# A change to a kernel

A Trainium2 kernel in raw Bass. Each change is traced through the code before it is run; then its result is given, and at the end why.

## The inputs

From the reference program:

~~~python
D_MODEL = 1024
BATCH = 1
SEQ = 128
DEPTH = 2
DEC_BATCH = 1
DEC_SEQ = 512
PAST_LEN = 128
GRID_W = 64
WIN_H = 8
WIN_W = 16
H_A = 8
HD_A = 64
A_WIDTH = H_A * HD_A
H_B = 4
HD_B = 128
B_WIDTH = H_B * HD_B
D_FF = 2816
N_MOD = 9
CHUNK = 128
Q_BLOCK = 128
ROPE_THETA = 10000.0
EPS = 1e-6
IN_COLS = 3 * A_WIDTH + 4 * B_WIDTH + 4 * H_B + 2 * D_MODEL
kernel_name = "hybrid_natten_mlstm_diffusion_step"
_drawn_inputs = setup_inputs
def setup_inputs(seed: int = 0) -> dict:
    key = jax.random.key(seed)
    ks = jax.random.split(key, 32)
    nrm = lambda k, shape, s=1.0: jax.random.normal(k, shape, jnp.float32) * s
    b_gates = jnp.concatenate([
        nrm(ks[24], (DEPTH, H_B), 0.1),
        3.0 + nrm(ks[25], (DEPTH, H_B), 0.5),
        nrm(ks[26], (DEPTH, H_B), 0.1),
        3.0 + nrm(ks[27], (DEPTH, H_B), 0.5)], axis=-1)
    return {
        "x_prompt": nrm(ks[0], (BATCH, SEQ, D_MODEL)),
        "x_sample": nrm(ks[1], (DEC_BATCH, DEC_SEQ, D_MODEL)),
        "cache_k": nrm(ks[2], (DEC_BATCH, DEPTH, PAST_LEN, H_A, HD_A)),
        "cache_v": nrm(ks[3], (DEC_BATCH, DEPTH, PAST_LEN, H_A, HD_A)),
        "state_C": nrm(ks[4], (DEC_BATCH, DEPTH, 2, H_B, HD_B, HD_B), 0.1),
        "state_n": nrm(ks[5], (DEC_BATCH, DEPTH, 2, H_B, HD_B), 0.3),
        "state_m": nrm(ks[6], (DEC_BATCH, DEPTH, 2, H_B), 0.5),
        "c": nrm(ks[7], (DEC_BATCH, D_MODEL)),
        "c_ctx": nrm(ks[8], (D_MODEL,)),
        "w_ada": nrm(ks[9], (DEPTH, D_MODEL, N_MOD * D_MODEL), D_MODEL ** -0.5),
        "b_ada": nrm(ks[10], (DEPTH, N_MOD * D_MODEL), 0.02),
        "g_norm": 1.0 + nrm(ks[11], (DEPTH, 3, D_MODEL), 0.05),
        "w_up1": nrm(ks[12], (DEPTH, D_MODEL, 2 * D_FF), D_MODEL ** -0.5),
        "w_dn1": nrm(ks[13], (DEPTH, D_FF, D_MODEL), D_FF ** -0.5),
        "w_in": nrm(ks[14], (DEPTH, D_MODEL, IN_COLS), D_MODEL ** -0.5),
        "b_gates": b_gates,
        "g_qn": 1.0 + nrm(ks[15], (DEPTH, HD_A), 0.05),
        "g_kn": 1.0 + nrm(ks[16], (DEPTH, HD_A), 0.05),
        "rpb": nrm(ks[17], (DEPTH, H_A, 2 * WIN_H - 1, 2 * WIN_W - 1), 0.1),
        "g_hn": 1.0 + nrm(ks[18], (DEPTH, B_WIDTH), 0.05),
        "w_pa": nrm(ks[19], (DEPTH, A_WIDTH, D_MODEL), A_WIDTH ** -0.5),
        "w_pb": nrm(ks[20], (DEPTH, B_WIDTH, D_MODEL), B_WIDTH ** -0.5),
        "w_o": nrm(ks[21], (DEPTH, D_MODEL, D_MODEL), D_MODEL ** -0.5),
        "w_up2": nrm(ks[22], (DEPTH, D_MODEL, 2 * D_FF), D_MODEL ** -0.5),
        "w_dn2": nrm(ks[23], (DEPTH, D_FF, D_MODEL), D_FF ** -0.5),
    }
def setup_inputs(seed=0):
    import zlib
    import numpy as np
    out = dict(_drawn_inputs(seed))
    spreads = {}
    factors = {'state_C': 4.77, 'state_n': 4.484, 'state_m': 8.0, 'g_qn': 8.0, 'rpb': 8.0, 'g_hn': 4.675}
    for name, (base, spread) in spreads.items():
        noise = np.random.default_rng([zlib.crc32(name.encode()), seed]).standard_normal(out[name].shape)
        drawn = base * np.exp(spread * noise) if base else spread * noise
        out[name] = __import__('jax').numpy.asarray(drawn.astype(out[name].dtype))
    for name, factor in factors.items():
        out[name] = (out[name] * factor).astype(out[name].dtype)
    return out
~~~

## The kernel

This version passes the check below. Parts that the changes do not touch are left out, as marked.

~~~python
from contextlib import ExitStack
import concourse.bass as bass
from concourse import mybir
F32 = mybir.dt.float32
F32R = mybir.dt.float32r
ACT = mybir.ActivationFunctionType
ALU = mybir.AluOpType
AX_X = mybir.AxisListType.X
P = 128
D_MODEL = 1024
KT = D_MODEL // P
DEPTH = 2
GRID_W = 64
NLAT = 512
NCTX = 128
NTOK = NLAT + NCTX
ROWS = NLAT // GRID_W
H_A, HD_A = 8, 64
H_B, HD_B = 4, 128
D_FF = 2816
N_MOD = 9
EPS = 1e-6
T1 = 384
T2 = NTOK - T1
R1 = T1 // GRID_W
CH = NTOK // P
LCH = NLAT // P
FF_PARTS = (8, 8, 6)
assert sum(FF_PARTS) * P == D_FF
VW = HD_B + 1
ROWP = 36
FROW = 64
QB_KEY = (0, 64, 192, 256)
QB_KIND = (0, 1, 1, 2)
WIN = 256
NUNIT = H_A * CH
C_ID, C_BO, C_ON, C_ROT, C_MASK, C_RESET = 0, 128, 256, 384, 512, 768
C_EPS = C_RESET + NTOK
C_ONE = C_EPS + 1
N_CONST = C_ONE + 1
P_GQK, P_GHN, P_BG, P_M0 = 0, 2, 6, 7
N_PAR = 8
ROW_STEPS, ROW_ABS, ROW_M = 18, 1, 8
NUM_FWD, NUM_BWD = 9, 10
NUM_STEPS = H_B * (NUM_FWD + NUM_BWD)
JOBS = N_MOD // 3
JOB_W = 3 * D_MODEL
JOB_PARTS = JOB_W // 1024
JOB_T = JOB_W // P
FFN_PAIRS = D_FF // P + 3 * KT // 2
INA_PAIRS, INB_PAIRS, OB_PAIRS, Y_PAIRS, O_PAIRS = 6, 6, 2, 2 * KT, KT // 2
MIX_PAIRS = INA_PAIRS + INB_PAIRS + OB_PAIRS + Y_PAIRS + O_PAIRS
PAIRS = 2 * FFN_PAIRS + MIX_PAIRS
SPLITS = (PAIRS + 1, PAIRS)
BUF = PAIRS // 2
X_UPD = 2 * 3 * KT + KT
X_IN = 16
H_TILES = 4 * KT
def build(nc, io):
    with ExitStack() as ctx:
        def sb(name, shape, dt=F32):
            return ctx.enter_context(nc.sbuf_tensor(name, shape, dt))
        def sem(name):
            return ctx.enter_context(nc.semaphore(name))
        x = sb("x", [P, KT, NTOK])
        h_hi = sb("h_hi", [P, KT, NTOK], F32R)
        h_lo = sb("h_lo", [P, KT, NTOK], F32R)
# ... lines 68 to 73 left out
        const = sb("const", [P, N_CONST])
        par = sb("par", [P, N_PAR])
# ... lines 76 to 81 left out
        small = sb("small", [P, 80])
        eps = const[:, C_EPS:C_EPS + 1]
        def area(at, *shape):
            n = 1
            for s in shape:
                n *= s
            a = pool[:, at:at + n]
            if len(shape) == 2:
                return a.rearrange("p (a b) -> p a b", b=shape[1])
            if len(shape) == 3:
                return a.rearrange("p (a b c) -> p a b c", b=shape[1], c=shape[2])
            return a
# ... lines 94 to 97 left out
        qkv = area(0, 12, NTOK)
        att = area(8 * NTOK, CH, H_A * HD_A)
        v_tok = area(7680, 8, 512)
        cache_v, cache_k = area(11776, 512), area(12288, 4, P)
        bias = area(12800, 6, 384)
        s_neg, p_att, p_t = area(15104, 2, 384), area(15872, 2, 384), area(16640, 2, 384)
        qsq, qrs = area(15104, 2, NTOK), area(16384, 1024)
        wt, st, hnum = area(5120, NTOK), area(5760, NTOK), area(6400, CH, VW)
        c_out = area(7045, 2, VW)
        v_aug = area(7680, CH, H_B, VW)
        k_tok = area(10260, CH, 512)
        cos, sin = area(10260, NTOK), area(10900, NLAT)
        hb = area(12820, CH, 512)
        num, kw = area(15380, CH, VW), area(16025, CH, P)
        col = area(16665, 4, CH * ROWP)
        row_gate, row_m_rel = area(17408, NTOK), area(18048, NTOK)
# ... lines 114 to 116 left out
        c_seq = [area(17408, LCH, VW), area(18688, LCH, VW)]
        hsq = area(10260, CH, 512)
        ob_sig, y = area(0, H_B, NTOK), area(2560, KT, NTOK)
        br_sig, ty = area(7680, 2, NTOK), area(8960, 2, NTOK)
        hbt = area(10260, 2, 512)
        ident, one = const[:, C_ID:C_ID + P], const[:, C_ONE:C_ONE + 1]
        head_ones, mean_ones = const[:, C_BO:C_BO + P], const[:, C_ON:C_ON + P]
        rot = const[:, C_ROT:C_ROT + P]
        mask = const[:, C_MASK:C_MASK + 2 * P].rearrange("p (a b) -> p a b", b=P)
        reset = const[:, C_RESET:C_RESET + NTOK]
        mprev, dec = small[:, 0:8], small[:, 8:48].rearrange("p (a b) -> p a b", b=CH)
        hss, den = small[:, 48:68], small[:, 68:73]
        gcols = col.rearrange("p k (c r) -> p k c r", r=ROWP)
        bank = [ctx.enter_context(nc.psum_tensor(f"pair{b}", [P, 3, 512], F32)) for b in range(2)]
        m1 = ctx.enter_context(nc.psum_tensor("m1", [P, 512], F32))
        m2 = ctx.enter_context(nc.psum_tensor("m2", [P, 512], F32))
        pa, pb = bank
        def piece1(b):
            return bank[b][:, 0:2, 0:T1]
        def piece2(b):
            return bank[b][:, 2, :].rearrange("p (a b) -> p a b", b=T2)
        def by_column(ap):
            return ap.rearrange("p (c r) -> p r c", r=ROWS)
        def by_row(ap):
            return ap.rearrange("p (r c) -> p r c", c=GRID_W)
# ... lines 142 to 149 left out
        taken = [sem("taken0"), sem("taken1")]
# ... lines 151 to 153 left out
        first_dv, first_pe = sem("first_dv"), sem("first_pe")
        ada_step = sem("ada_step")
        acc_zeroed, ada_summed, mods = sem("acc_zeroed"), sem("ada_summed"), sem("mods")
        sq_ready, ssum_step, ms_done = sem("sq_ready"), sem("ssum_step"), sem("ms_done")
        ln_done, rstd_ready = sem("ln_done"), sem("rstd_ready")
        h_scaled, h_hi_ready, h_lo_ready = (sem(s) for s in ("h_scaled", "h_hi_ready", "h_lo_ready"))
        cache_in = sem("cache_in")
        silu_done, g_hi_ready, g_lo_ready = (sem(s) for s in ("silu_done", "g_hi_ready", "g_lo_ready"))
        gate_taken = sem("gate_taken")
        qsq_ready, qss_done, qln_done, qrs_ready, qk_normed = (sem(s) for s in ("qsq_ready", "qss_done", "qln_done", "qrs_ready", "qk_normed"))
        vt_done, vt_taken = sem("vt_done"), sem("vt_taken")
        bias_in = [sem("bias_in0"), sem("bias_in1")]
        s_done, s_taken, p_ready, pt_done, pt_taken = (sem(s) for s in ("s_done", "s_taken", "p_ready", "pt_done", "pt_taken"))
        pv_done, rinv_ready, att_ready = sem("pv_done"), sem("rinv_ready"), sem("att_ready")
        at_done, at_hi, at_lo = sem("at_done"), sem("at_hi"), sem("at_lo")
        kv_out, rope_in = sem("kv_out"), sem("rope_in")
        gq = sem("gq")
# ... lines 171 to 184 left out
        INA = FFN_PAIRS
        INB = INA + INA_PAIRS
        OB = INB + INB_PAIRS
        YS = OB + OB_PAIRS
        OS = YS + Y_PAIRS
        F2 = OS + O_PAIRS
        def fills(l, pair):
            return l * BUF + pair // 2 + 1
        def filled(l, pair):
            return l * PAIRS + pair + 2
        def ada_steps(l, j):
            return l * (JOBS * KT) + (j + 1) * KT
        def row_of(n):
            return 32 * (n % 2) + n // 2
        def steps_before(l, n):
            return l * NUM_STEPS + (n // 2) * (NUM_FWD + NUM_BWD) + (n % 2) * NUM_FWD
        def at_views(dst, c):
            src = pa[:, c % 2, :]
            if c == LCH:
                return src.rearrange("p (f t) -> p f t", f=4), dst[:, 0:4, NLAT:NTOK]
            w = GRID_W // LCH
            return (src.rearrange("p (f c r) -> p f c r", f=4, r=ROWS),
                    dst[:, 0:4, 0:NLAT].rearrange("p f (r c) -> p f c r", r=ROWS)[:, :, c * w:(c + 1) * w, :])
        settled = sem("settled")
        def settle(eng):
            eng.sem_inc(settled, 1)
        block = ctx.enter_context(nc.Block())
        @block.sync
        def _(sp):
            for s in range(2):
                sp.sem_inc(raw_free[s], 1)
            def load(s, l, use, src):
                sp.wait_ge(raw_free[s], l * SPLITS[s] + use + 1)
                sp.dma_start(w_raw[:, s, 0:src.shape[-1]], src).then_inc(landed[s], 16)
            def stream(l, pairs, use, src):
                with sp.Fori(0, pairs) as i:
                    for s in range(2):
                        load(s, l, use[s] + i, src[l, bass.ds(i * 2 + s, 1), :, :].rearrange("a p n -> p (a n)"))
            def ada(n, at):
                for j in range(JOB_PARTS):
                    sp.wait_ge(ada_step, n * JOB_PARTS + (j + 1))
                    sp.dma_start(ada_w[:, j:j + 1, :], io["w_ada"][bass.ds(at, 1), :, j * 1024:(j + 1) * 1024]
                                 .rearrange("a p n -> p a n")).then_inc(ada_in[j], 16)
            def ffn(l, use, up, dn, dn_last, jobs):
                for f, n in enumerate(FF_PARTS):
                    first = sum(FF_PARTS[:f])
                    part, before = up[:, 2 * first:2 * (first + n)], [u + first + 4 * f for u in use]
                    if f < len(jobs):
                        with sp.Fori(0, KT) as i:
                            for s in range(2):
                                load(s, l, before[s] + i, part[l, bass.ds(i * 2 + s, 1), :, :]
                                     .rearrange("a p n -> p (a n)"))
                            ada(i + ada_steps(l, jobs[f]), i + (l * (JOBS * KT) + jobs[f] * KT))
                    else:
                        stream(l, n, before, part)
                    src = dn[:, f * KT:(f + 1) * KT] if f < 2 else dn_last
                    stream(l, KT // 2, [u + first + n + 4 * f for u in use], src)
# ... lines 242 to 289 left out
            def split_lo(s, l, n):
                po.wait_ge(hi_ready[s], l * SPLITS[s] + n + 1)
                nc.gpsimd.tensor_tensor(w_lo[:, s, :], w_raw[:, s, :], w_hi[:, s, :].bitcast(F32),
                                        ALU.subtract).then_inc(lo_ready[s], 1)
                po.wait_ge(lo_ready[s], l * SPLITS[s] + n + 1)
                po.sem_inc(raw_free[s], 1)
# ... lines 296 to 346 left out
        def _(ac):
# ... lines 348 to 356 left out
            def split_hi(s, l, n):
                ac.wait_ge(strip_done[s], l * SPLITS[s] + n + 1)
                ac.wait_ge(landed[s], (l * SPLITS[s] + n) * 16 + 16)
                nc.scalar.activation(w_hi[:, s, :], w_raw[:, s, :], ACT.Copy).then_inc(hi_ready[s], 1)
            def squares(n, done, pair):
                for k in (2 * pair, 2 * pair + 1):
                    if done is not None:
                        ac.wait_ge(x_upd, done + (k + 1))
                    if k >= 3:
                        ac.wait_ge(ssum_step, n * (KT - 1) + (k - 2))
                    nc.scalar.activation(sq[:, k % 2, :] if k else ssum, x[:, k, :], ACT.Square).then_inc(sq_ready, 1)
            def norm(l, i):
                n = l * 3 + i
                ac.wait_ge(ms_done, n + 1)
                nc.scalar.activation(rstd[:, 0:T1], m1[:, 0:T1], ACT.Ln, bias=eps).then_inc(ln_done, 1)
                nc.scalar.activation(rstd[:, T1:NTOK], m2[:, 0:T2], ACT.Ln, bias=eps).then_inc(ln_done, 1)
                ac.wait_ge(ln_done, n * 2 + 2)
                nc.scalar.activation(rstd, rstd, ACT.Exp, scale=-0.5).then_inc(rstd_ready, 1)
                for k in range(KT):
                    ac.wait_ge(h_scaled, n * KT + (k + 1))
                    for g, cols in ((0, slice(0, NLAT)), (1, slice(NLAT, NTOK))):
                        ins = nc.scalar.activation(h_hi[:, k, cols], hx[:, k % 2, cols], ACT.Identity,
                                                   bias=mod[:, 3 * i * KT + k, g:g + 1])
                    ins.then_inc(h_hi_ready, 1)
            def last_pairs(l, at, n, done, next_splits=True):
                for i in range(KT // 2):
                    if i < KT // 2 - 1 or next_splits:
                        for s in range(2):
                            split_hi(s, l, at[s] + i)
                    squares(n, done, i)
            def ffn(l, base, split, j, last):
                for f, n in enumerate(FF_PARTS):
                    first = sum(FF_PARTS[:f])
                    at = base + first + 4 * f
                    with ac.Fori(0, n // 2) as q:
                        for b in range(2):
                            for s in range(2):
                                split_hi(s, l, q * 2 + (at + b + 1 + (split if s == 0 else 0)))
                            ac.wait_ge(strip_done[1], q * 2 + filled(l, at + b))
                            nc.scalar.activation(sg[:, b, 0:T1], bank[b][:, 0, 0:T1], ACT.Silu)
                            nc.scalar.activation(sg[:, b, T1:NTOK], bank[b][:, 2, 0:T2], ACT.Silu)\
                                .then_inc(silu_done, 1)
                            ac.wait_ge(taken[b], q + (fills(l, at + b) + 1))
                            nc.scalar.activation(g_hi[:, bass.ds(q * 2 + b, 1), :],
                                                 gt[:, b:b + 1, :], ACT.Copy).then_inc(g_hi_ready, 1)
                    at += n
                    if f < 2:
                        with ac.Fori(0, KT // 2) as i:
                            for s in range(2):
                                split_hi(s, l, i + (at + 1 + (split if s == 0 else 0)))
                    else:
                        last_pairs(l, (at + 1 + split, at + 1), l * 3 + 1 + 2 * j,
                                   l * X_UPD + X_IN + (2, 6)[j] * KT, not last)
            def q_rs(l, t):
                nc.scalar.activation(qrs[:, 0:NLAT], m1[:], ACT.Ln, bias=eps).then_inc(qln_done, 1)
                nc.scalar.activation(qrs[:, NLAT:NTOK], m2[:, 0:NCTX], ACT.Ln, bias=eps).then_inc(qln_done, 1)
                ac.wait_ge(qln_done, (l * 8 + t) * 2 + 2)
                nc.scalar.activation(qrs[:, 0:NTOK], qrs[:, 0:NTOK], ACT.Exp, scale=-0.5).then_inc(qrs_ready, 1)
            ac.wait_ge(x_upd, X_IN)
            for p in range(KT // 2):
                squares(0, None, p)
            with ac.Fori(0, DEPTH) as l:
                ac.wait_ge(x_upd, l * X_UPD + X_IN)
                ac.dma_start(par[:], io["par"][bass.ds(l, 1)].rearrange("a p n -> p (a n)")).then_inc(par_in, 16)
                for s in range(2):
                    split_hi(s, l, 0)
                norm(l, 0)
                ffn(l, F1, 0, 0, False)
                norm(l, 1)
                ac.wait_ge(mods, l * (3 * JOBS) + 9)
                ac.dma_start(cache_v, io["cache_v"][bass.ds(l, 1)].rearrange("a p n -> p (a n)")).then_inc(cache_in, 16)
                ac.dma_start(cache_k, io["cache_k"][bass.ds(l, 1)].rearrange("a p f n -> p (a f) n")).then_inc(cache_in, 16)
                with ac.Fori(0, INA_PAIRS) as i:
                    for s in range(2):
                        split_hi(s, l, i + (INA + 1))
                split_hi(0, l, INB + 1)
                for t in range(8):
                    n = l * 8 + t
                    ac.wait_ge(taken[(t // 2) % 2], fills(l, INA + t // 2) + 1)
                    if t >= 2:
                        ac.wait_ge(qss_done, n - 1)
                    nc.scalar.activation(qsq[:, t % 2, :], qkv[:, t, :], ACT.Square).then_inc(qsq_ready, 1)
                    if t >= 1:
                        ac.wait_ge(qss_done, n)
                        ac.wait_ge(qk_normed, n - 1) if t >= 2 else None
                        q_rs(l, t - 1)
                ac.wait_ge(qss_done, l * 8 + 8)
                ac.wait_ge(qk_normed, l * 8 + 7)
                q_rs(l, 7)
                for i in range(8):
                    ac.wait_ge(vt_done, l * 8 + i + 1)
                    nc.scalar.activation(v_tok[:, i, :], (pa if i % 2 == 0 else pb)[:, 2, :], ACT.Copy)\
                        .then_inc(vt_taken, 1)
                for u in range(NUNIT + 1):
                    n = l * NUNIT + u
# ... lines 452 to 475 left out
                ac.wait_ge(row_step, l * ROW_STEPS + ROW_ABS)
                nc.scalar.activation(row_exp[fr, :], row_exp[fr, :], ACT.Exp, scale=-1.0).then_inc(row_act, 1)
                ac.wait_ge(row_act, l * 2 + 1)
                nc.scalar.activation(row_exp[fr, :], row_exp[fr, :], ACT.Ln, bias=1.0).then_inc(row_act, 1)
                for c in range(CH):
                    ac.wait_ge(va_done, l * CH + c + 1)
                    nc.scalar.activation(v_aug[:, c, :, 0:HD_B], (pb[:, 1, :], pb[:, 2, :])[c % 2]
                                         .rearrange("p (h d) -> p h d", h=H_B), ACT.Copy).then_inc(va_taken, 1)
                ac.wait_ge(cols_done, l * 2 + 2)
                nc.scalar.activation(col[:, 0, :], m1[:, 0:180], ACT.Copy).then_inc(cols_ready, 1)
                nc.scalar.activation(col[:, 1, :], m1[:, 180:360], ACT.Exp).then_inc(cols_ready, 1)
                nc.scalar.activation(small[:, 8:48], m1[:, 360:400], ACT.Exp).then_inc(cols_ready, 1)
                nc.scalar.activation(col[:, 2, :], m2[:, 0:180], ACT.Exp).then_inc(cols_ready, 1)
                nc.scalar.activation(col[:, 3, :], m2[:, 180:360], ACT.Exp, scale=-1.0).then_inc(cols_ready, 1)
                ac.wait_ge(cols_ready, l * 5 + 5)
                for n in range(2 * H_B):
# ... lines 492 to 531 left out
        def _(pe):
            def passes(s, k, t, out1, out2, xh, xl, begin, end, shared=False):
                w = slice(k * P, (k + 1) * P)
                for j, (a, b) in enumerate(((w_hi, xh), (w_hi, xl), (w_lo, xh))):
                    first, last = begin and j == 0, end and j == 2
                    nc.tensor.matmul(out1, a[:, s, w], b[:, t, 0:T1], start=first, stop=last)
                    mm = nc.tensor.matmul(out2, a[:, s, w], b[:, t, T1:NTOK], start=first and not (shared and s == 1),
                                          stop=last and not (shared and s == 0))
                return mm
            def strip(s, l, n, out1, out2, xh, xl, tiles):
                pe.wait_ge(lo_ready[s], l * SPLITS[s] + n + 1)
                for k, t in enumerate(tiles):
                    mm = passes(s, k, t, out1, out2, xh, xl, k == 0, k == len(tiles) - 1)
                mm.then_inc(strip_done[s], 1)
            def pair(l, at, pos, xh, xl, tiles, ready=None, extra=0, q=0, tiles1=None):
                b = at % 2
                pe.wait_ge(taken[b], q + fills(l, at))
                out = [(bank[b][:, s, 0:T1], bank[b][:, 2, s * T2:(s + 1) * T2]) for s in range(2)]
                before = [q * 2 + (at + (extra if s == 0 else 0)) for s in range(2)]
                if ready is None:
                    for s in range(2):
                        strip(s, l, before[s], *out[s], xh, xl, tiles1 if s and tiles1 else tiles)
                    return
                for s in range(2):
                    pe.wait_ge(lo_ready[s], l * SPLITS[s] + before[s] + 1)
                for k in tiles:
                    pe.wait_ge(h_lo_ready, ready + (k + 1))
                    for s in range(2):
                        mm = passes(s, k, k, *out[s], xh, xl, k == 0, k == len(tiles) - 1, True)
                        if k == len(tiles) - 1:
                            mm.then_inc(strip_done[s], 1)
            def pairs(l, at, count, xh, xl, tiles, ready=None, extra=0):
                settle(pe)
                if ready is not None:
                    for b in range(2):
                        pair(l, at + b, b, xh, xl, tiles, None if b else ready, extra)
                with pe.Fori(0 if ready is None else 1, count // 2) as q:
                    for b in range(2):
                        pair(l, at + b, b, xh, xl, tiles, None, extra, q)
            def norm(l, i):
                n = l * 3 + i
                pe.wait_ge(ssum_step, n * (KT - 1) + (KT - 1))
                nc.tensor.matmul(m1[:, 0:T1], mean_ones, ssum[:, 0:T1], start=True, stop=True)
                nc.tensor.matmul(m2[:, 0:T2], mean_ones, ssum[:, T1:NTOK], start=True, stop=True).then_inc(ms_done, 1)
            def modulation(job):
                pe.wait_ge(ada_step, job * (KT * JOB_PARTS) + (KT * JOB_PARTS + JOB_PARTS))
                settle(pe)
                sum_partitions(JOB_T)
            def sum_partitions(tiles):
                for t in range(tiles):
                    for g in range(2):
                        mm = nc.tensor.matmul(m1[:, 2 * t + g:2 * t + g + 1], ada_acc[:, g, t * P:(t + 1) * P], one,
                                              start=True, stop=True)
                mm.then_inc(ada_summed, 1)
            def ffn(l, base, extra, j, jobs):
                for f, n in enumerate(FF_PARTS):
                    at = base + sum(FF_PARTS[:f]) + 4 * f
                    pairs(l, at, n, h_hi, h_lo, range(KT), None if f else l * H_TILES + (0, 3 * KT)[j], extra)
                    pe.wait_ge(g_lo_ready, (l * 2 + j) * (D_FF // P) + sum(FF_PARTS[:f + 1]) + 2)
                    pairs(l, at + n, KT // 2, g_hi, g_lo, range(n), None, extra)
                    if f < len(jobs):
                        if f:
                            pe.wait_ge(mods, l * (3 * JOBS) + 3 * jobs[f] + 3)
                        modulation(l * JOBS + (jobs[f] + 1))
# ... lines 596 to 608 left out
            with pe.Fori(0, DEPTH) as l:
                pe.wait_ge(mods, l * (3 * JOBS) + 3)
                norm(l, 0)
                ffn(l, F1, 0, 0, (0, 1))
                pe.wait_ge(mods, l * (3 * JOBS) + 9)
                norm(l, 1)
                pairs(l, INA, INA_PAIRS, h_hi, h_lo, range(KT), l * H_TILES + KT)
                strip(0, l, INB, m1[:, 0:T1], m2[:, 0:T2], h_hi, h_lo, range(KT))
                pe.wait_ge(gate_taken, l * 2 + 2)
                for t in range(8):
                    n = l * 8 + t
                    pe.wait_ge(qsq_ready, n + 1)
                    if t >= 1:
                        pe.wait_ge(qln_done, n * 2)
                    nc.tensor.matmul(m1[:], head_ones, qsq[:, t % 2, 0:NLAT], start=True, stop=True)
                    nc.tensor.matmul(m2[:, 0:NCTX], head_ones, qsq[:, t % 2, NLAT:NTOK], start=True, stop=True)\
                        .then_inc(qss_done, 1)
                pe.wait_ge(taken[0], fills(l, INB - 2) + 1)
                pe.wait_ge(taken[1], fills(l, INB - 1) + 1)
                for i in range(8):
                    if i >= 2:
                        pe.wait_ge(vt_taken, l * 8 + i - 1)
                    t0 = 64 * i if i < 7 else NLAT
                    for f in range(4):
                        mm = nc.tensor.transpose((pa if i % 2 == 0 else pb)[:, 2, f * P:(f + 1) * P],
                                                 qkv[:, 8 + f, t0:t0 + P], ident)
                    mm.then_inc(vt_done, 1)
                pe.wait_ge(qk_normed, l * 8 + 8)
                pe.wait_ge(cache_in, l * 32 + 32)
                def scores(u):
                    h, qb = u // CH, u % CH
# ... lines 640 to 647 left out
                    k = cache_k[hp, h // 2, :] if qb < LCH else qkv[hp, 4 + h // 2, NLAT:NTOK]
                    nc.tensor.matmul(out[:, WIN:384], q, k, start=True, stop=True).then_inc(s_done, 1)
                def parts(u):
                    return range(3) if u % CH < LCH else range(2, 3)
                def turn(u):
                    n = l * NUNIT + u
                    pe.wait_ge(p_ready, n + 1)
                    if u == 0:
                        pe.wait_ge(vt_taken, l * 8 + 8)
                    if u >= 2:
                        pe.wait_ge(pt_taken, n - 1)
                    out = (pa[:, 2, :], pb[:, 0, :])[u % 2]
                    for j in parts(u):
                        mm = nc.tensor.transpose(out[:, j * P:(j + 1) * P], p_att[:, u % 2, j * P:(j + 1) * P], ident)
                    mm.then_inc(pt_done, 1)
# ... lines 663 to 790 left out
        def _(dv):
# ... lines 792 to 794 left out
            def norm(l, i):
                n, m = (l * 3 + i) * KT, l * H_TILES + (0, KT, 3 * KT)[i]
                both = ((0, slice(0, NLAT)), (1, slice(NLAT, NTOK)))
                dv.wait_ge(rstd_ready, l * 3 + i + 1)
                def low(k):
                    dv.wait_ge(h_hi_ready, m + k + 1)
                    for g, cols in both:
                        ins = nc.vector.scalar_tensor_tensor(h_lo[:, k, cols], hx[:, k % 2, cols],
                                                             mod[:, 3 * i * KT + k, g:g + 1],
                                                             h_hi[:, k, cols].bitcast(F32), ALU.add, ALU.subtract)
                    ins.then_inc(h_lo_ready, 1)
                for k in range(KT):
                    if k >= 2:
                        dv.wait_ge(h_lo_ready, m + k - 1)
                    for g, cols in both:
                        ins = nc.vector.scalar_tensor_tensor(hx[:, k % 2, cols], x[:, k, cols], mod_a[:, i, k, g:g + 1],
                                                             rstd[:, cols], ALU.mult, ALU.mult)
                    ins.then_inc(h_scaled, 1)
                    if k >= 1:
                        low(k - 1)
                low(KT - 1)
            def sum_squares(n, pair):
                for k in (2 * pair, 2 * pair + 1):
                    if k == 0:
                        continue
                    dv.wait_ge(sq_ready, n * KT + (k + 1))
                    if k >= 2:
                        dv.wait_ge(ssum_step, n * (KT - 1) + (k - 1))
                    nc.vector.tensor_tensor(ssum, ssum, sq[:, k % 2, :], ALU.add).then_inc(ssum_step, 1)
            def zero_acc(job):
                nc.vector.memset(ada_acc, 0.0).then_inc(acc_zeroed, 1)
                dv.wait_ge(acc_zeroed, job + 1)
            def ada(n, k):
                for j in range(JOB_PARTS):
                    dv.wait_ge(ada_in[j], n * 16 + (16 - 16 * KT))
                    dv.wait_ge(ada_step, n * JOB_PARTS + (j + 1))
                    for g in range(2):
                        cols = slice(j * 1024, (j + 1) * 1024)
                        ins = nc.vector.scalar_tensor_tensor(ada_acc[:, g:g + 1, cols], ada_w[:, j:j + 1, :],
                                                             cond[:, bass.ds(k, 1), g:g + 1].rearrange("p a b -> p (a b)"),
                                                             ada_acc[:, g:g + 1, cols], ALU.mult, ALU.add)
                    ins.then_inc(ada_step, 1)
# ... lines 837 to 864 left out
            def done_tile(q, b, s):
                return bass.ds(q * 4 + (2 * b + s), 1)
            def gate_at(which, t, g):
                return gate[:, which, t, g]
            def add_pairs(l, at, done, which, n=None):
                if n is not None:
                    for p in range(KT // 2):
                        if p >= 1:
                            sum_squares(n, p - 1)
                        add_to_x(l, at + p % 2, done + 2 * p, which, p // 2)
                    sum_squares(n, KT // 2 - 1)
                    return
                settle(dv)
                with dv.Fori(0, KT // 4) as q:
                    for b in range(2):
                        add_to_x(l, at + b, q * 4 + (done + 2 * b), which, q)
            def ffn(l, base, j, jobs):
                step = JOB_T + KT
                for f, n in enumerate(FF_PARTS):
                    first = sum(FF_PARTS[:f])
                    at = base + first + 4 * f
                    if f < len(jobs):
                        zero_acc(l * JOBS + (jobs[f] + 1))
                    settle(dv)
                    with dv.Fori(0, n // 2) as q:
                        for b in range(2):
                            if f < len(jobs):
                                ada(q * 2 + (b + ada_steps(l, jobs[f])), q * 2 + b)
                            done = q * 2 + (l * 2 + j) * (D_FF // P) + (first + b)
                            dv.wait_ge(silu_done, done + 1)
                            dv.wait_ge(g_lo_ready, done + 1)
                            nc.vector.tensor_tensor(gt[:, b, 0:T1], sg[:, b, 0:T1], bank[b][:, 1, 0:T1], ALU.mult)
                            nc.vector.tensor_tensor(gt[:, b, T1:NTOK], sg[:, b, T1:NTOK], bank[b][:, 2, T2:2 * T2],
                                                    ALU.mult).then_inc(taken[b], 1)
                            dv.wait_ge(g_hi_ready, done + 1)
                            nc.vector.tensor_tensor(g_lo[:, bass.ds(q * 2 + b, 1), :], gt[:, b:b + 1, :],
                                                    g_hi[:, bass.ds(q * 2 + b, 1), :].bitcast(F32), ALU.subtract)\
                                .then_inc(g_lo_ready, 1)
                    add_pairs(l, at + n, l * X_UPD + (X_IN + (0, 4 * KT)[j] + f * KT), 2 * j,
                              l * 3 + 1 + 2 * j if f == 2 else None)
                    if f < len(jobs):
                        job = jobs[f]
                        modulation(l * JOBS + (job + 1), (job + 1) % JOBS, l * (JOBS * step) + job * step)
# ... lines 908 to 923 left out
            with dv.Fori(0, DEPTH) as l:
                norm(l, 0)
                ffn(l, F1, 0, (0, 1))
                norm(l, 1)
                dv.wait_ge(par_in, l * 16 + 16)
                settle(dv)
                with dv.Fori(0, INA_PAIRS // 2) as q:
                    for b in range(2):
                        dv.wait_ge(strip_done[1], q * 2 + filled(l, INA + b))
                        for s in range(2):
                            dst = by_column(qkv[:, bass.ds(q * 4 + (2 * b + s), 1), 0:NLAT].rearrange("p a n -> p (a n)"))
                            end = s * T2 + NLAT - T1
                            nc.vector.tensor_copy(dst[:, 0:R1, :], by_row(bank[b][:, s, 0:T1]))
                            nc.vector.tensor_copy(dst[:, R1:ROWS, :], by_row(bank[b][:, 2, s * T2:end]))
                        nc.vector.tensor_copy(qkv[:, bass.ds(q * 4 + 2 * b, 2), NLAT:NTOK],
                                              piece2(b)[:, :, NLAT - T1:T2]).then_inc(taken[b], 1)
                gr = slice(0, FROW + ROWP)
                dv.wait_ge(strip_done[0], l * SPLITS[0] + INB + 2)
                nc.vector.tensor_scalar(row_gate[gr, 0:T1], m1[gr, 0:T1], par[gr, P_BG:P_BG + 1], None, ALU.add)\
                    .then_inc(gate_taken, 1)
                nc.vector.tensor_scalar(row_gate[gr, T1:NTOK], m2[gr, 0:T2], par[gr, P_BG:P_BG + 1], None, ALU.add)\
                    .then_inc(gate_taken, 1)
                nc.vector.tensor_scalar(small[:, 73:74], par[:, P_GQK:P_GQK + 1], HD_A ** -0.5, None, ALU.mult)\
                    .then_inc(gq, 1)
                dv.wait_ge(gq, l + 1)
                for t in range(8):
                    dv.wait_ge(qrs_ready, l * 8 + t + 1)
                    g = small[:, 73:74] if t < 4 else par[:, P_GQK + 1:P_GQK + 2]
                    nc.vector.scalar_tensor_tensor(qkv[:, t, :], qkv[:, t, :], g, qrs[:, 0:NTOK], ALU.mult, ALU.mult)\
                        .then_inc(qk_normed, 1)
                for u in range(NUNIT + 2):
                    n = l * NUNIT + u
                    if u < NUNIT:
                        h, qb = u // CH, u % CH
                        if qb == 0:
                            dv.wait_ge(bias_in[h % 2], (l * 4 + h // 2) * 16 + 16)
# ... lines 960 to 964 left out
                        nc.vector.tensor_tensor_reduce(s_neg[:, u % 2, lo:384], pa[:, u % 2, lo:384],
                                                       bias[:, 3 * (h % 2) + kind, lo:384], -1.0, 3.0e38,
                                                       ALU.add, ALU.min, stat[:, 0, u:u + 1]).then_inc(s_taken, 1)
                    if 1 <= u <= NUNIT:
                        dv.wait_ge(p_ready, n)
# ... lines 970 to 983 left out
                with dv.Fori(0, INB_PAIRS // 2) as q:
                    for b in range(2):
                        dv.wait_ge(strip_done[1], q * 2 + filled(l, INB + b))
                        nc.vector.tensor_copy(qkv[:, bass.ds(q * 4 + 2 * b, 2), 0:T1], piece1(b))
                        nc.vector.tensor_copy(qkv[:, bass.ds(q * 4 + 2 * b, 2), T1:NTOK], piece2(b)).then_inc(taken[b], 1)
                dv.wait_ge(rope_in, l * 16 + 16)
                for t in range(8):
# ... lines 991 to 996 left out
                    if t == 0:
                        dv.wait_ge(taken[0], fills(l, OB - 2) + 1)
                        dv.wait_ge(taken[1], fills(l, OB - 1) + 1)
                    nc.vector.scalar_tensor_tensor(qkv[:, t, :], qkv[:, t, :], sc, cos, ALU.mult, ALU.mult)\
                        .then_inc(rope_step, 1)
# ... lines 1002 to 1006 left out
                def step(ins):
                    ins.then_inc(row_step, 1)
                    at[0] = at[0] + 1
                    dv.wait_ge(row_step, at[0])
# ... lines 1011 to 1037 left out
                def chunks(ap):
                    return ap.rearrange("p (c t) -> p c t", t=P)
# ... lines 1040 to 1121 left out
                def h_low(c):
                    dv.wait_ge(ht_hi, l * CH + c + 1)
                    v.tensor_tensor(g_lo[:, 4:8, c * P:(c + 1) * P], hbt[:, c % 2, :].rearrange("p (f t) -> p f t", f=4),
                                    g_hi[:, 4:8, c * P:(c + 1) * P].bitcast(F32), ALU.subtract).then_inc(ht_lo, 1)
# ... lines 1126 to 1152 left out
def kernel(x_prompt, x_sample, cache_k, cache_v, state_C, state_n, state_m, c, c_ctx,
# ... lines 1154 to 1158 left out
    A = np.asarray
    f32 = np.float32
    def strips(w):
        w = A(w)
        l, k, n = w.shape
        return w.reshape(l, k // P, P, n // P, P).transpose(0, 3, 2, 1, 4).reshape(l, n // P, P, k)
    def columns(v, tiles):
        v = A(v)
        return v.reshape(v.shape[0], -1, tiles, P).transpose(0, 3, 1, 2).reshape(v.shape[0], P, -1)
    def interleave(a, b):
        return np.stack([a, b], axis=2).reshape(a.shape[0], -1, *a.shape[2:])
    def up(w):
        s = strips(w)
        return interleave(s[:, :D_FF // P], s[:, D_FF // P:])
    def down(w):
        w, out, r = A(w), [], 0
        for n in FF_PARTS:
            out.append(strips(w[:, r:r + n * P]))
            r += n * P
        return np.concatenate(out[:2], axis=1), out[2]
# ... lines 1179 to 1184 left out
    for to, j in gate_at:
        wg[:, :, to:to + H_B] = win[:, :, aw + bw + j * H_B:aw + bw + (j + 1) * H_B]
    par = np.zeros((DEPTH, P, N_PAR), f32)
    par[:, :, P_GQK] = np.tile(A(g_qn), (1, 2))
    par[:, :, P_GQK + 1] = np.tile(A(g_kn), (1, 2))
    par[:, :, P_GHN:P_BG] = columns(g_hn, H_B)
    for to, j in gate_at:
# ... lines 1192 to 1196 left out
    job_par = np.roll(np.concatenate([ba, gn], axis=1), -1, axis=0).reshape(-1, P).T
    ada = A(w_ada).reshape(DEPTH, KT, P, JOBS, JOB_W).transpose(0, 3, 1, 2, 4).reshape(DEPTH * JOBS, KT, P, JOB_W)
    ada = np.roll(ada, -1, axis=0).reshape(-1, P, JOB_W)
    const = np.zeros((P, N_CONST), f32)
    i = np.arange(P)
    const[:, C_ID:C_ID + P] = np.eye(P)
    const[:, C_BO:C_BO + P] = (i[:, None] // HD_A == i[None] // HD_A) / HD_A
    const[:, C_ON:C_ON + P] = 1.0 / D_MODEL
    half = HD_B // 2
    for m in range(half):
        const[m + half, C_ROT + m] = -1.0
        const[m, C_ROT + m + half] = 1.0
    const[:, C_MASK:C_MASK + P] = np.where(i[:, None] <= i[None], 0.0, 1e30)
# ... lines 1210 to 1219 left out
    rope = np.zeros((P, NTOK + NLAT), f32)
    rope[:, :NLAT] = np.tile(np.cos(ang).T, (2, 1))
    rope[:, NLAT:NTOK] = 1.0
    rope[:, NTOK:] = np.tile(np.sin(ang).T, (2, 1))
# ... lines 1224 to 1226 left out
    bias = np.zeros((DEPTH, H_A, P, 3, 3 * P), f32)
# ... lines 1228 to 1235 left out
    xs = np.concatenate([A(x_sample)[0], A(x_prompt)[0]], axis=0)
    sc, sn = A(state_C)[0], A(state_n)[0]
    state = np.concatenate([sc.transpose(0, 4, 2, 1, 3), sn.transpose(0, 3, 2, 1)[..., None]], axis=4)
    arrays = {
        "x": xs.T.reshape(KT, P, NTOK).transpose(1, 0, 2),
        "cond": np.stack([A(c)[0].reshape(KT, P).T, A(c_ctx).reshape(KT, P).T], axis=2),
        "const": const, "rope": rope, "par": par, "bias": bias,
        "cache_k": A(cache_k)[0].reshape(DEPTH, P, 4, P).transpose(0, 3, 2, 1),
        "cache_v": A(cache_v)[0].reshape(DEPTH, P, H_A * HD_A),
        "state_c": state.reshape(DEPTH, P, 2 * H_B, VW),
        "w_ada": ada, "job_par": job_par, "up1": up(w_up1), "dn1a": ff1, "dn1b": ff1b, "wg": strips(wg)[:, 0],
        "w_in": w_in_s, "w_pab": interleave(strips(w_pa), strips(w_pb)), "w_o": strips(w_o),
        "up2": up(w_up2), "dn2a": ff2, "dn2b": ff2b,
# ... lines 1249 to 1252 left out
    io, feed = {}, {}
    for name, a in arrays.items():
        a = np.ascontiguousarray(a)
        feed[f"in_{name}"] = a
        io[name] = nc.dram_tensor(f"in_{name}", a.shape, F32, kind="ExternalInput").ap()
    for name, shape in outs.items():
        io[name] = nc.dram_tensor(f"out_{name}", shape, F32, kind="ExternalOutput").ap()
# ... lines 1260 to 1262 left out
    def cache(a):
        return a.transpose(0, 3, 2, 1).reshape(1, DEPTH, NCTX, H_A, HD_A)
# ... lines 1265 to 1270 left out
~~~

## The check

Each version is built for the chip and then run in the instruction-level simulator with its race detector on. The run must end, and the outputs must be finite and agree with the reference within bounds. A version can fail by a data race, a semaphore race, a deadlock, NaN or inf, wrong values, a read of memory that it has not written, or a refusal by the build. The simulator fills memory that was never written with NaN and refuses most reads of bytes that still belong to an earlier tile.

## Change 1, to the kernel above

~~~diff
--- before.py
+++ after.py
@@ -34,7 +34,7 @@
 QB_KIND = (0, 1, 1, 2)
 WIN = 256
 NUNIT = H_A * CH
-C_ID, C_BO, C_ON, C_ROT, C_MASK, C_RESET = 0, 128, 256, 384, 512, 768
+C_ID, C_SEL, C_ON, C_ROT, C_MASK, C_RESET = 0, 128, 256, 384, 512, 768
 C_EPS = C_RESET + NTOK
 C_ONE = C_EPS + 1
 N_CONST = C_ONE + 1
@@ -102,6 +102,7 @@
         bias = area(12800, 6, 384)
         s_neg, p_att, p_t = area(15104, 2, 384), area(15872, 2, 384), area(16640, 2, 384)
         qsq, qrs = area(15104, 2, NTOK), area(16384, 1024)
+        head_pick = area(18304, 1024)
         wt, st, hnum = area(5120, NTOK), area(5760, NTOK), area(6400, CH, VW)
         c_out = area(7045, 2, VW)
         v_aug = area(7680, CH, H_B, VW)
@@ -120,7 +121,8 @@
         br_sig, ty = area(7680, 2, NTOK), area(8960, 2, NTOK)
         hbt = area(10260, 2, 512)
         ident, one = const[:, C_ID:C_ID + P], const[:, C_ONE:C_ONE + 1]
-        head_ones, mean_ones = const[:, C_BO:C_BO + P], const[:, C_ON:C_ON + P]
+        head_sel = const[:, C_SEL:C_SEL + P].rearrange("p (t r) -> p t r", r=16)
+        mean_ones = const[:, C_ON:C_ON + P]
         rot = const[:, C_ROT:C_ROT + P]
         mask = const[:, C_MASK:C_MASK + 2 * P].rearrange("p (a b) -> p a b", b=P)
         reset = const[:, C_RESET:C_RESET + NTOK]
@@ -157,10 +159,11 @@
         sq_ready, ssum_step, ms_done = sem("sq_ready"), sem("ssum_step"), sem("ms_done")
         ln_done, rstd_ready = sem("ln_done"), sem("rstd_ready")
         h_scaled, h_hi_ready, h_lo_ready = (sem(s) for s in ("h_scaled", "h_hi_ready", "h_lo_ready"))
-        cache_in = sem("cache_in")
+        cache_in, pick_in = sem("cache_in"), sem("pick_in")
         silu_done, g_hi_ready, g_lo_ready = (sem(s) for s in ("silu_done", "g_hi_ready", "g_lo_ready"))
         gate_taken = sem("gate_taken")
-        qsq_ready, qss_done, qln_done, qrs_ready, qk_normed = (sem(s) for s in ("qsq_ready", "qss_done", "qln_done", "qrs_ready", "qk_normed"))
+        qsq_ready, qss_done, qln_done, qrs_ready = (sem(s) for s in ("qsq_ready", "qss_done", "qln_done", "qrs_ready"))
+        q_rms_done, qk_normed = sem("q_rms_done"), sem("qk_normed")
         vt_done, vt_taken = sem("vt_done"), sem("vt_taken")
         bias_in = [sem("bias_in0"), sem("bias_in1")]
         s_done, s_taken, p_ready, pt_done, pt_taken = (sem(s) for s in ("s_done", "s_taken", "p_ready", "pt_done", "pt_taken"))
@@ -194,6 +197,8 @@
             return l * PAIRS + pair + 2
         def ada_steps(l, j):
             return l * (JOBS * KT) + (j + 1) * KT
+        def q_rms_out(t):
+            return (m1[:, 0:T1], m2[:, 0:T2]) if t % 2 == 0 else (pa[:, 0, 0:T1], pa[:, 1, 0:T2])
         def row_of(n):
             return 32 * (n % 2) + n // 2
         def steps_before(l, n):
@@ -407,11 +412,18 @@
                     else:
                         last_pairs(l, (at + 1 + split, at + 1), l * 3 + 1 + 2 * j,
                                    l * X_UPD + X_IN + (2, 6)[j] * KT, not last)
-            def q_rs(l, t):
-                nc.scalar.activation(qrs[:, 0:NLAT], m1[:], ACT.Ln, bias=eps).then_inc(qln_done, 1)
-                nc.scalar.activation(qrs[:, NLAT:NTOK], m2[:, 0:NCTX], ACT.Ln, bias=eps).then_inc(qln_done, 1)
-                ac.wait_ge(qln_done, (l * 8 + t) * 2 + 2)
-                nc.scalar.activation(qrs[:, 0:NTOK], qrs[:, 0:NTOK], ACT.Exp, scale=-0.5).then_inc(qrs_ready, 1)
+            def q_squares(l, pair):
+                ac.wait_ge(taken[pair % 2], fills(l, INA + pair) + 1)
+                for t in (2 * pair, 2 * pair + 1):
+                    if t >= 2:
+                        ac.wait_ge(qss_done, l * 8 + (t - 1))
+                    nc.scalar.activation(qsq[:, t % 2, :], qkv[:, t, :], ACT.Square).then_inc(qsq_ready, 1)
+            def q_rs(l):
+                ac.wait_ge(qss_done, l * 8 + 8)
+                nc.scalar.activation(qrs[0:16, 0:T1], m1[0:16, 0:T1], ACT.Ln, bias=eps[0:16]).then_inc(qln_done, 1)
+                nc.scalar.activation(qrs[0:16, T1:NTOK], m2[0:16, 0:T2], ACT.Ln, bias=eps[0:16]).then_inc(qln_done, 1)
+                ac.wait_ge(qln_done, l * 2 + 2)
+                nc.scalar.activation(qrs[0:16, 0:NTOK], qrs[0:16, 0:NTOK], ACT.Exp, scale=-0.5).then_inc(qrs_ready, 1)
             ac.wait_ge(x_upd, X_IN)
             for p in range(KT // 2):
                 squares(0, None, p)
@@ -424,25 +436,17 @@
                 ffn(l, F1, 0, 0, False)
                 norm(l, 1)
                 ac.wait_ge(mods, l * (3 * JOBS) + 9)
+                ac.dma_start(head_pick[0:16, :], io["pick"]).then_inc(pick_in, 16)
                 ac.dma_start(cache_v, io["cache_v"][bass.ds(l, 1)].rearrange("a p n -> p (a n)")).then_inc(cache_in, 16)
                 ac.dma_start(cache_k, io["cache_k"][bass.ds(l, 1)].rearrange("a p f n -> p (a f) n")).then_inc(cache_in, 16)
-                with ac.Fori(0, INA_PAIRS) as i:
-                    for s in range(2):
-                        split_hi(s, l, i + (INA + 1))
+                for i in range(INA_PAIRS):
+                    for s in range(2):
+                        split_hi(s, l, INA + 1 + i)
+                    if i < 4:
+                        q_squares(l, i)
+                    if i == 4:
+                        q_rs(l)
                 split_hi(0, l, INB + 1)
-                for t in range(8):
-                    n = l * 8 + t
-                    ac.wait_ge(taken[(t // 2) % 2], fills(l, INA + t // 2) + 1)
-                    if t >= 2:
-                        ac.wait_ge(qss_done, n - 1)
-                    nc.scalar.activation(qsq[:, t % 2, :], qkv[:, t, :], ACT.Square).then_inc(qsq_ready, 1)
-                    if t >= 1:
-                        ac.wait_ge(qss_done, n)
-                        ac.wait_ge(qk_normed, n - 1) if t >= 2 else None
-                        q_rs(l, t - 1)
-                ac.wait_ge(qss_done, l * 8 + 8)
-                ac.wait_ge(qk_normed, l * 8 + 7)
-                q_rs(l, 7)
                 for i in range(8):
                     ac.wait_ge(vt_done, l * 8 + i + 1)
                     nc.scalar.activation(v_tok[:, i, :], (pa if i % 2 == 0 else pb)[:, 2, :], ACT.Copy)\
@@ -612,20 +616,33 @@
                 ffn(l, F1, 0, 0, (0, 1))
                 pe.wait_ge(mods, l * (3 * JOBS) + 9)
                 norm(l, 1)
-                pairs(l, INA, INA_PAIRS, h_hi, h_lo, range(KT), l * H_TILES + KT)
-                strip(0, l, INB, m1[:, 0:T1], m2[:, 0:T2], h_hi, h_lo, range(KT))
-                pe.wait_ge(gate_taken, l * 2 + 2)
-                for t in range(8):
-                    n = l * 8 + t
-                    pe.wait_ge(qsq_ready, n + 1)
-                    if t >= 1:
-                        pe.wait_ge(qln_done, n * 2)
-                    nc.tensor.matmul(m1[:], head_ones, qsq[:, t % 2, 0:NLAT], start=True, stop=True)
-                    nc.tensor.matmul(m2[:, 0:NCTX], head_ones, qsq[:, t % 2, NLAT:NTOK], start=True, stop=True)\
-                        .then_inc(qss_done, 1)
+                settle(pe)
+                for i in range(INA_PAIRS):
+                    pair(l, INA + i, i % 2, h_hi, h_lo, range(KT), l * H_TILES + KT if i == 0 else None)
+                    for t in range(2 * (i - 1), 2 * i) if 1 <= i <= 4 else ():
+                        pe.wait_ge(qsq_ready, l * 8 + t + 1)
+                        nc.tensor.matmul(m1[0:16, 0:T1], head_sel[:, t, :], qsq[:, t % 2, 0:T1], start=t == 0, stop=t == 7)
+                        nc.tensor.matmul(m2[0:16, 0:T2], head_sel[:, t, :], qsq[:, t % 2, T1:NTOK],
+                                         start=t == 0, stop=t == 7).then_inc(qss_done, 1)
+                def q_rms(t):
+                    if t >= 2:
+                        pe.wait_ge(qk_normed, l * 8 + (t - 1))
+                    pick, out = head_pick[0:16, t * P:(t + 1) * P], q_rms_out(t)
+                    nc.tensor.matmul(out[0], pick, qrs[0:16, 0:T1], start=True, stop=True)
+                    nc.tensor.matmul(out[1], pick, qrs[0:16, T1:NTOK], start=True, stop=True).then_inc(q_rms_done, 1)
+                pe.wait_ge(qrs_ready, l + 1)
+                pe.wait_ge(pick_in, l * 16 + 16)
                 pe.wait_ge(taken[0], fills(l, INB - 2) + 1)
+                settle(pe)
+                q_rms(0)
+                q_rms(1)
                 pe.wait_ge(taken[1], fills(l, INB - 1) + 1)
+                strip(0, l, INB, pb[:, 0, 0:T1], pb[:, 2, 0:T2], h_hi, h_lo, range(KT))
                 for i in range(8):
+                    if i < 6:
+                        q_rms(i + 2)
+                    if i == 1:
+                        pe.wait_ge(gate_taken, l * 2 + 2)
                     if i >= 2:
                         pe.wait_ge(vt_taken, l * 8 + i - 1)
                     t0 = 64 * i if i < 7 else NLAT
@@ -927,6 +944,9 @@
                 norm(l, 1)
                 dv.wait_ge(par_in, l * 16 + 16)
                 settle(dv)
+                nc.vector.tensor_scalar(small[:, 73:74], par[:, P_GQK:P_GQK + 1], HD_A ** -0.5, None, ALU.mult)\
+                    .then_inc(gq, 1)
+                settle(dv)
                 with dv.Fori(0, INA_PAIRS // 2) as q:
                     for b in range(2):
                         dv.wait_ge(strip_done[1], q * 2 + filled(l, INA + b))
@@ -937,20 +957,23 @@
                             nc.vector.tensor_copy(dst[:, R1:ROWS, :], by_row(bank[b][:, 2, s * T2:end]))
                         nc.vector.tensor_copy(qkv[:, bass.ds(q * 4 + 2 * b, 2), NLAT:NTOK],
                                               piece2(b)[:, :, NLAT - T1:T2]).then_inc(taken[b], 1)
+                dv.wait_ge(gq, l + 1)
+                def q_norm(t):
+                    dv.wait_ge(q_rms_done, l * 8 + t + 1)
+                    g, out = small[:, 73:74] if t < 4 else par[:, P_GQK + 1:P_GQK + 2], q_rms_out(t)
+                    nc.vector.scalar_tensor_tensor(qkv[:, t, 0:T1], qkv[:, t, 0:T1], g, out[0], ALU.mult, ALU.mult)
+                    nc.vector.scalar_tensor_tensor(qkv[:, t, T1:NTOK], qkv[:, t, T1:NTOK], g, out[1], ALU.mult, ALU.mult)\
+                        .then_inc(qk_normed, 1)
+                for t in range(3):
+                    q_norm(t)
                 gr = slice(0, FROW + ROWP)
                 dv.wait_ge(strip_done[0], l * SPLITS[0] + INB + 2)
-                nc.vector.tensor_scalar(row_gate[gr, 0:T1], m1[gr, 0:T1], par[gr, P_BG:P_BG + 1], None, ALU.add)\
+                nc.vector.tensor_scalar(row_gate[gr, 0:T1], pb[gr, 0, 0:T1], par[gr, P_BG:P_BG + 1], None, ALU.add)\
                     .then_inc(gate_taken, 1)
-                nc.vector.tensor_scalar(row_gate[gr, T1:NTOK], m2[gr, 0:T2], par[gr, P_BG:P_BG + 1], None, ALU.add)\
+                nc.vector.tensor_scalar(row_gate[gr, T1:NTOK], pb[gr, 2, 0:T2], par[gr, P_BG:P_BG + 1], None, ALU.add)\
                     .then_inc(gate_taken, 1)
-                nc.vector.tensor_scalar(small[:, 73:74], par[:, P_GQK:P_GQK + 1], HD_A ** -0.5, None, ALU.mult)\
-                    .then_inc(gq, 1)
-                dv.wait_ge(gq, l + 1)
-                for t in range(8):
-                    dv.wait_ge(qrs_ready, l * 8 + t + 1)
-                    g = small[:, 73:74] if t < 4 else par[:, P_GQK + 1:P_GQK + 2]
-                    nc.vector.scalar_tensor_tensor(qkv[:, t, :], qkv[:, t, :], g, qrs[:, 0:NTOK], ALU.mult, ALU.mult)\
-                        .then_inc(qk_normed, 1)
+                for t in range(3, 8):
+                    q_norm(t)
                 for u in range(NUNIT + 2):
                     n = l * NUNIT + u
                     if u < NUNIT:
@@ -1200,7 +1223,8 @@
     const = np.zeros((P, N_CONST), f32)
     i = np.arange(P)
     const[:, C_ID:C_ID + P] = np.eye(P)
-    const[:, C_BO:C_BO + P] = (i[:, None] // HD_A == i[None] // HD_A) / HD_A
+    const[:, C_SEL:C_SEL + P] = (i[None] % 16 == 2 * (i[None] // 16) + i[:, None] // HD_A) / HD_A
+    pick = (np.arange(16)[:, None] == np.arange(1024)[None] // HD_A).astype(f32)
     const[:, C_ON:C_ON + P] = 1.0 / D_MODEL
     half = HD_B // 2
     for m in range(half):
@@ -1239,7 +1263,7 @@
     arrays = {
         "x": xs.T.reshape(KT, P, NTOK).transpose(1, 0, 2),
         "cond": np.stack([A(c)[0].reshape(KT, P).T, A(c_ctx).reshape(KT, P).T], axis=2),
-        "const": const, "rope": rope, "par": par, "bias": bias,
+        "const": const, "pick": pick, "rope": rope, "par": par, "bias": bias,
         "cache_k": A(cache_k)[0].reshape(DEPTH, P, 4, P).transpose(0, 3, 2, 1),
         "cache_v": A(cache_v)[0].reshape(DEPTH, P, H_A * HD_A),
         "state_c": state.reshape(DEPTH, P, 2 * H_B, VW),
~~~

### Trace

1. The diff, in order.
- `C_BO` becomes `C_SEL`, at the same 128 columns of `const`.
- `head_pick = area(18304, 1024)` is new; `head_ones` gives way to `head_sel`, 8 tiles of 16 columns.
- Semaphores `pick_in` and `q_rms_done` are new. `q_rms_out(t)` gives m1/m2 for even t and pa banks 0/1 for odd t.
- ACT: `q_squares` and a single `q_rs` on 16 rows run inside an unrolled INA loop. A DMA loads `head_pick`.
- PE: the INA pairs are unrolled with accumulating sums in m1/m2, then come `q_rms`, the gate strip in pb banks 0 and 2, and the transposes.
- DVE: `gq` moves up, `q_norm` reads PSUM, and the gate reads pb.
- Host: the selector values and a new `pick` array.

2. Does the selector match the pick? Column c = 16t + r of `const` is 1/64 where `r == 2t + p // 64`. For t=0, rows 0 and 1 take the two heads; for t=7, rows 14 and 15. Every tile adds zero to the other rows, so 16 rows hold 16 means. `pick` is 1 where row == col // 64; columns t*128..t*128+127 select row 2t for the first 64 and 2t+1 for the rest. The broadcast matches the old block matrix.

3. Accumulation in m1/m2. `start=t == 0, stop=t == 7`, with outputs `m1[0:16, 0:T1]` (384 columns) and `m2[0:16, 0:T2]` (256). The Trainium skill (PSUM page) says a starting matmul clears its whole bank over the quadrants it writes. Between t=0 and t=7 PE only writes pa or pb in `pair`, so no other start touches banks 6 or 7. The ACT readers of the norm result finished before pair INA, since `pair` waits on `h_lo_ready`. Closed.

4. Pair numbering. FFN_PAIRS = 22 + 12 = 34, so INA=34, INB=40, BUF=51. Unrolled, `before` is INA+i and `fills` is pair//2+1, which equals the old `q + fills(l, INA + b)`. The ready form is used only at i=0, as before.

5. Can ACT and PE block each other? ACT i=0: split 35 waits for strip 34, then squares 0 and 1 need `taken[0]` of pair 34. PE runs pair 34, pair 35 (its split already issued), then sums t=0,1. ACT i=1: split 36 after strip 35, then t=2 waits `qss_done` 1 and t=3 waits 2; both are PE work before pair 36. Middle trip i=3: split 38 after strip 37; t=6 waits 5 and t=7 waits 6, from t=4,5 summed after pair 37. At i=4, split 39 precedes `q_rs`, whose `qss_done` 8 comes after pair 38, on inputs squared at i=3. At i=5 ACT splits slot 0 number 40 (gate) and slot 1 number 40. No cycle.

6. qsq slot reuse. Slot t%2 is rewritten after `qss_done >= l*8 + t-1`, meaning tile t-2 was summed. Closed by that wait.

7. The tail in order. PE waits `qrs_ready` l+1, `pick_in` and `taken[0]` of pair 38, then `q_rms(0)` writes m1/m2, already read by both Ln instructions (`qln_done`, then Exp). `q_rms(1)` writes pa banks 0/1, freed by `taken[0]`. The gate strip into pb 0 and 2 follows `taken[1]` of pair 39. DVE: `q_norm(0)`, `q_norm(1)`, then `q_norm(2)`, which needs `q_rms(2)`. That waits `qk_normed` 1 only. Next DVE takes the gate; PE at i=1 has issued `q_rms(3)` (waits 2) and waits for `gate_taken` 2. At i=3, `q_rms(5)` waits 4, met by `q_norm(3)` after the gate. Last, `q_rms(7)` at i=5 waits 6, met by `q_norm(5)`. All can advance.

8. Bank conflicts. Is m1 rewritten under a reader? `q_rms(t)` requires `qk_normed >= t-1`, the completion of q_norm(t-2), the last reader of that bank set. Transposes use pa bank 2 and pb bank 2; the first use of pb bank 2 follows `gate_taken` 2, the second gate copy. ACT reads bank 2 of pa while DVE reads 0 or 1: different banks. Scores into pa wait `qk_normed` 8. Closed.

9. The gate split. ACT's `split_hi(0, l, INB + 1)` waits for the gate strip, which needs the split at i=5, the first two `q_rms` and DVE's INA copies. None depends on the later split. ACT then serves `vt_done`. Closed.

10. Ordering of qkv. `q_norm(t)` overwrites `qkv[:, t]` after `q_rms_done`, itself after every square through `qrs_ready`. Its own earlier copy is covered through `taken` and that chain. V tiles 8 to 11 are transposed after both `taken` waits. The increment on the second of the two DVE writes covers both, as that queue is strict FIFO per the Trainium skill's TensorE page; reader PE waits for 8.

11. Operands. Each `scalar_tensor_tensor` has one SBUF tensor and one PSUM tensor; the Trainium skill (PSUM page) allows one PSUM tensor input. K=16 matmuls start at partition 0. `eps[0:16]` matches 16 rows. `small[:, 73:74]` is written after `par_in`, and `gq` l+1 is waited before the first use; the previous layer's reads precede it through the qk_normed chain. `den` ends at 73, so nothing overlaps it.

12. Memory of the pool. qsq is 15104..16384, qrs 16384..17408, row_gate 17408..18048, head_pick 18304..19328. During its life qsq, qrs, row_gate, cache, bias (ends 15104) and v_tok (ends 11776) are disjoint from it. `row_m_rel` (18048..18688) and `c_seq[1]` come in the later INB phase; PE has passed all `q_rms` by then. The qsq write is now earlier, but pair 34 required all `h_lo_ready`, so norm buffers are finished, and `mods` 9 covers the modulation work.

13. Does the pool reach 19328, and do `hx` or `rstd` lie under head_pick? The DMA starts after ACT's own part of norm(l,1), when DVE's last `low(7)` may still read `hx`. The pool's size and those areas are in left-out lines, as are the Pool and SP bodies. The visible maximum is `c_seq[1]` at 18688+516 = 19204, so 124 more columns (496 bytes) are needed at most beyond it. Not decidable here. The diff changes no size.

14. `pick` lifetime: layer 1 reloads identical bytes after `mods` 18, and `pick_in` 32 is waited; the DMA is the only one on that semaphore. Written before read.

15. Weighing. No fault was found in counts, banks or values. The riskiest new access is `q_rms(3)` overwriting pa banks 0/1 read by `q_norm(1)`, closed by `pe.wait_ge(qk_normed, l * 8 + (t - 1))`. The remaining doubt is head_pick's region against unseen areas. The forecast is a pass.

Verdict before the run: it passes the check (chance of passing: 82 in 100).

### Result

The version passed the check.

## Why change 1 passed

A near version was refused by the build:

~~~text
AssertionError: matmul: the stationary operand (lhsT) lowers to [[1410, 16], [1, 2], [0, 64]], which must be a [K, M] pattern with exactly one free dimension (got 3 dims including the partition dim); slice or rearrange lhsT so its free dims merge (the compiler back end: "RHS AP can only have one free dimension")
  line 1281, in kernel: build(nc, io)
  line 533, in build: @block.tensor
  line 635, in _: q_rms(0)
  line 630, in q_rms: nc.tensor.matmul(out[0], pick, qrs[0:16, 0:T1], start=True, stop=True)
~~~

From that version to this one:

~~~diff
--- before.py
+++ after.py
@@ -103,4 +103,5 @@
         s_neg, p_att, p_t = area(15104, 2, 384), area(15872, 2, 384), area(16640, 2, 384)
         qsq, qrs = area(15104, 2, NTOK), area(16384, 1024)
+        head_pick = area(18304, 1024)
         wt, st, hnum = area(5120, NTOK), area(5760, NTOK), area(6400, CH, VW)
         c_out = area(7045, 2, VW)
@@ -159,5 +160,5 @@
         ln_done, rstd_ready = sem("ln_done"), sem("rstd_ready")
         h_scaled, h_hi_ready, h_lo_ready = (sem(s) for s in ("h_scaled", "h_hi_ready", "h_lo_ready"))
-        cache_in = sem("cache_in")
+        cache_in, pick_in = sem("cache_in"), sem("pick_in")
         silu_done, g_hi_ready, g_lo_ready = (sem(s) for s in ("silu_done", "g_hi_ready", "g_lo_ready"))
         gate_taken = sem("gate_taken")
@@ -436,4 +437,5 @@
                 norm(l, 1)
                 ac.wait_ge(mods, l * (3 * JOBS) + 9)
+                ac.dma_start(head_pick[0:16, :], io["pick"]).then_inc(pick_in, 16)
                 ac.dma_start(cache_v, io["cache_v"][bass.ds(l, 1)].rearrange("a p n -> p (a n)")).then_inc(cache_in, 16)
                 ac.dma_start(cache_k, io["cache_k"][bass.ds(l, 1)].rearrange("a p f n -> p (a f) n")).then_inc(cache_in, 16)
@@ -626,9 +628,9 @@
                     if t >= 2:
                         pe.wait_ge(qk_normed, l * 8 + (t - 1))
-                    pick = ident[0:16, 2 * t:2 * t + 2, None].broadcast_to([16, 2, HD_A])
-                    out = q_rms_out(t)
+                    pick, out = head_pick[0:16, t * P:(t + 1) * P], q_rms_out(t)
                     nc.tensor.matmul(out[0], pick, qrs[0:16, 0:T1], start=True, stop=True)
                     nc.tensor.matmul(out[1], pick, qrs[0:16, T1:NTOK], start=True, stop=True).then_inc(q_rms_done, 1)
                 pe.wait_ge(qrs_ready, l + 1)
+                pe.wait_ge(pick_in, l * 16 + 16)
                 pe.wait_ge(taken[0], fills(l, INB - 2) + 1)
                 settle(pe)
@@ -1223,4 +1225,5 @@
     const[:, C_ID:C_ID + P] = np.eye(P)
     const[:, C_SEL:C_SEL + P] = (i[None] % 16 == 2 * (i[None] // 16) + i[:, None] // HD_A) / HD_A
+    pick = (np.arange(16)[:, None] == np.arange(1024)[None] // HD_A).astype(f32)
     const[:, C_ON:C_ON + P] = 1.0 / D_MODEL
     half = HD_B // 2
@@ -1261,5 +1264,5 @@
         "x": xs.T.reshape(KT, P, NTOK).transpose(1, 0, 2),
         "cond": np.stack([A(c)[0].reshape(KT, P).T, A(c_ctx).reshape(KT, P).T], axis=2),
-        "const": const, "rope": rope, "par": par, "bias": bias,
+        "const": const, "pick": pick, "rope": rope, "par": par, "bias": bias,
         "cache_k": A(cache_k)[0].reshape(DEPTH, P, 4, P).transpose(0, 3, 2, 1),
         "cache_v": A(cache_v)[0].reshape(DEPTH, P, H_A * HD_A),
~~~

The change turns eight full-width broadcasts of the mean square into 16 summed rows, then spreads each pair of rows back over 128 partitions in `q_rms`. That spreading matmul is the place that broke in the near version.

Its stationary operand was `ident[0:16, 2 * t:2 * t + 2, None].broadcast_to([16, 2, HD_A])`. The two columns step by 1 and the 64 repeats by 0, so they cannot merge. The message prints `[[1410, 16], [1, 2], [0, 64]]` and gives the deciding rule: lhsT must have exactly one free dimension. The 1410 is `N_CONST`, the row of `const`.

The passing version stores the repeats. `pick` on the host holds the 0/1 rows, and `head_pick[0:16, t * P:(t + 1) * P]` is one contiguous run of 128 columns. `head_sel[:, t, :]` is likewise one run of 16.

The stored copy adds a first-read duty, met by `pe.wait_ge(pick_in, l * 16 + 16)` before `q_rms(0)`. It sits at 18304 to 19328, past `row_gate`, which ends at 18048 and is written while later picks are still read.

The reused banks are kept by `pe.wait_ge(qk_normed, l * 8 + (t - 1))`: `q_rms(3)` needs 2, so `q_norm(1)` has finished with `pa` banks 0 and 1.

The trace in hindsight. The forecast was right. Steps 3, 5, 7 and 8 decided it: they followed the sums through m1 and m2, the ACT and PE interleaving, and the `qk_normed` values 1, 2, 4 and 6, all of which recount. Step 11 tested start partitions and PSUM inputs but never counted the free dimensions of the stationary operand, the rule that the near version broke; `head_pick` satisfies it. Step 13 rested on left-out lines: the pool's size and the areas of `hx` and `rstd`. The pass settles that 19328 columns fit and that the simulator's race detector met no conflict there; it settles nothing about the chip.

To carry over. When a matmul's stationary operand is rebuilt from a slice or a broadcast, write out its [step, count] pairs and check that the free ones merge into one. If a stored copy replaces the broadcast, check also its load's wait and what shares its columns.
